# A change to a kernel

A Trainium2 kernel in Tile. Each change is traced through the code before it is run; then its result is given, and at the end why.

## The inputs

From the reference program:

~~~python
D_MODEL = 1024
BATCH = 1
SEQ = 512
DEPTH = 2
DEC_BATCH = 1
DEC_SEQ = 32
PAST_LEN = 512
CHUNK = 64
N_EVEN = (DEPTH + 1) // 2
N_ODD = DEPTH // 2
MIX_WIDTH = D_MODEL
SB_WIDTH = MIX_WIDTH // 2
SB_HEAD_DIM = 64
N_SB_HEADS = SB_WIDTH // SB_HEAD_DIM
SB_SCALE = SB_HEAD_DIM ** -0.5
Q_BLOCK = 128
D_RNN = MIX_WIDTH // 2
N_LRU_BLOCKS = 8
LRU_BLOCK = D_RNN // N_LRU_BLOCKS
CONV_W = 4
LRU_C = 8.0
IN_WIDTH = 3 * SB_WIDTH + 2 * D_RNN
POOL_WINDOWS = (2, 4, 8, 16)
N_POOL_GROUPS = len(POOL_WINDOWS)
POOL_GROUP = D_MODEL // N_POOL_GROUPS
POOL_BUF = max(POOL_WINDOWS) - 1
D_FF = -(-8 * D_MODEL // (3 * 256)) * 256
EPS = 1e-6
kernel_name = "stickbreak_rglru_pool_streaming_step"
_drawn_inputs = setup_inputs
def setup_inputs(seed: int = 0) -> dict:
    key = jax.random.key(seed)
    ks = jax.random.split(key, 32)
    def nrm(k, shape, scale=1.0):
        return jax.random.normal(k, shape, jnp.float32) * scale
    a0 = jax.random.uniform(ks[14], (N_EVEN, D_RNN), jnp.float32, minval=0.9, maxval=0.999) ** (1.0 / LRU_C)
    return {
        "x_prompt": nrm(ks[0], (BATCH, SEQ, D_MODEL)),
        "x_sample": nrm(ks[1], (DEC_BATCH, DEC_SEQ, D_MODEL)),
        "cache_sb_k": nrm(ks[2], (N_EVEN, DEC_BATCH, PAST_LEN, N_SB_HEADS, SB_HEAD_DIM)),
        "cache_sb_v": nrm(ks[3], (N_EVEN, DEC_BATCH, PAST_LEN, N_SB_HEADS, SB_HEAD_DIM)),
        "state_lru_h": nrm(ks[4], (N_EVEN, DEC_BATCH, D_RNN), 0.5),
        "state_lru_conv": nrm(ks[5], (N_EVEN, DEC_BATCH, CONV_W - 1, D_RNN)),
        "state_pool": nrm(ks[6], (N_ODD, DEC_BATCH, POOL_BUF, D_MODEL)),
        "hyb_w_in": nrm(ks[7], (N_EVEN, D_MODEL, IN_WIDTH), D_MODEL ** -0.5),
        "hyb_conv_w": nrm(ks[8], (N_EVEN, CONV_W, D_RNN), CONV_W ** -0.5),
        "hyb_conv_b": nrm(ks[9], (N_EVEN, D_RNN), 0.01),
        "hyb_rg_w": nrm(ks[10], (N_EVEN, N_LRU_BLOCKS, LRU_BLOCK, LRU_BLOCK), LRU_BLOCK ** -0.5),
        "hyb_rg_b": nrm(ks[11], (N_EVEN, D_RNN), 0.01),
        "hyb_ig_w": nrm(ks[12], (N_EVEN, N_LRU_BLOCKS, LRU_BLOCK, LRU_BLOCK), LRU_BLOCK ** -0.5),
        "hyb_ig_b": nrm(ks[13], (N_EVEN, D_RNN), 0.01),
        "hyb_lambda": jnp.log(a0) - jnp.log1p(-a0),
        "hyb_w_out": nrm(ks[15], (N_EVEN, MIX_WIDTH, D_MODEL), MIX_WIDTH ** -0.5),
        "pool_w": nrm(ks[16], (N_ODD, N_POOL_GROUPS, POOL_GROUP, POOL_GROUP), POOL_GROUP ** -0.5),
        "pool_scale": 1.0 + nrm(ks[17], (N_ODD, D_MODEL), 0.1),
        "norm_mix": 1.0 + nrm(ks[18], (DEPTH, D_MODEL), 0.1),
        "norm_ffn": 1.0 + nrm(ks[19], (DEPTH, D_MODEL), 0.1),
        "ffn_gate": nrm(ks[20], (DEPTH, D_MODEL, D_FF), D_MODEL ** -0.5),
        "ffn_up": nrm(ks[21], (DEPTH, D_MODEL, D_FF), D_MODEL ** -0.5),
        "ffn_down": nrm(ks[22], (DEPTH, D_FF, D_MODEL), D_FF ** -0.5),
        "norm_final": 1.0 + nrm(ks[23], (D_MODEL,), 0.1),
    }
def setup_inputs(seed=0):
    import zlib
    import numpy as np
    out = dict(_drawn_inputs(seed))
    spreads = {}
    factors = {'hyb_rg_b': 8.0, 'hyb_ig_b': 8.0}
    for name, (base, spread) in spreads.items():
        noise = np.random.default_rng([zlib.crc32(name.encode()), seed]).standard_normal(out[name].shape)
        drawn = base * np.exp(spread * noise) if base else spread * noise
        out[name] = __import__('jax').numpy.asarray(drawn.astype(out[name].dtype))
    for name, factor in factors.items():
        out[name] = (out[name] * factor).astype(out[name].dtype)
    return out
~~~

## The kernel

This version passes the check below. Parts that the changes do not touch are left out, as marked.

~~~python
import math
from contextlib import ExitStack
import concourse.bass as bass
import concourse.tile as tile
from concourse import mybir
from concourse.masks import make_identity
from concourse._compat import with_exitstack
F32 = mybir.dt.float32
F32R = mybir.dt.float32r
AF = mybir.ActivationFunctionType
ALU = mybir.AluOpType
P = 128
NS, NP = 32, 512
T = NS + NP
HN = T // 2
HALVES = ((0, slice(0, HN)), (1, slice(HN, T)))
LAST = (slice(0, NS + 256), slice(NS + 256, T))
D = 1024
KD = D // P
NH, DH = 8, 64
DR = 512
# ... lines 22 to 28 stand in the diff
    ctx: ExitStack,
    tc: tile.TileContext,
    x_prompt, x_sample, cache_k, cache_v, st_h, st_conv, st_pool,
    w_in, conv_w, conv_b, rg_w, rg_b, ig_w, ig_b, lam, w_out,
    pool_w, pool_scale, norm_mix, norm_ffn, ffn_gate, ffn_up, ffn_down, norm_final,
    y_p, y_s, k_p, v_p, h_p, c_p, pl_p, k_s, v_s, h_s, c_s, pl_s,
):
    nc = tc.nc
# ... lines 37 to 47 stand in the diff
        return f"{s}_{uid[0]}"
    def accp():
        return pacc.tile([P, 2, 512], F32, tag="acc", name=nm("acc"))
# ... lines 51 to 70 stand in the diff
    nosync = mybir.DependencyInfo(mybir.DependencyClass.NoSync, mybir.DependencyReason.DATA)
    phases = [[], []]
    def phase(table):
# ... lines 74 to 77 left out
    def act(*a, **k):
        i = ac.activation(*a, **k).ins
        for p in phases[0]:
            tc.add_manual_dep(i, p.name, nosync, reason="table")
        phases[1].append(i)
    W0 = w_in[0]
# ... lines 84 to 92 stand in the diff
    ident = cst.tile([P, P], F32, name="ident")
    make_identity(nc, ident)
    ones = cst.tile([P, P], F32, name="ones")
    gp.memset(ones, 1.0)
    eps = cst.tile([P, 1], F32, name="eps")
    gp.memset(eps, EPS)
    vec = cst.tile([96, P], F32, name="vec")
    flat = lambda a, r: a.rearrange(r, p=P)
    for r0, n, src in (
# ... lines 102 to 112 left out
    ):
        gp.dma_start(vec[r0 : r0 + n], src)
    m01 = cst.tile([P, NS], F32, name="m01")
# ... lines 116 to 119 left out
    mone = cst.tile([P, NS], F32, name="mone")
    gp.tensor_scalar(mone, m01, -1.0, 1.0, op0=ALU.mult, op1=ALU.add)
    cols0 = cst.tile([P, KD], F32, name="cols0")
    pc = small()
    pe.transpose(pc[:, :KD], gvec, ident[:KD, :KD])
# ... lines 125 to 139 stand in the diff
        for j, (a, b) in enumerate(seq):
            for h, s in parts:
                pe.matmul(ps[:, h, : s.stop - s.start], lhsT=a[:, wi, :], rhs=b[:, s],
                          start=first and j == 0, stop=last and j == 2)
    def gemm_steps(ps, src, xh, xl, order=None, parts=HALVES):
        n = src.shape[0] // P
        step = 8 if n == 8 else n // 2
        w = [None]
        def one(pos, j, i):
            if j == 0:
                w[0] = load_w(src[pos * P : (pos + step) * P, :], step)
            mm3(ps, w[0], i, xh[pos + i], xl[pos + i], pos + j == 0, pos + j == n - 1, parts)
        return [lambda a=(pos, j, i): one(*a)
                for pos in range(0, n, step) for j, i in enumerate(order or range(step))]
# ... lines 154 to 156 left out
    x = big.tile([P, KD, T], F32, name="x")
    def finish_rs(ss, parts):
        rt = s2.tile([P, 8], F32, tag="rt", name=nm("rt"), bufs=1)
        for r, c0, c1 in parts:
            act(rt[r, c0:c1], ss[r, c0:c1], AF.Sqrt, bias=eps[r], scale=1.0 / D)
            ve.reciprocal(rt[r, c0:c1], rt[r, c0:c1])
        return rt
    def spread(r, rt, ts):
        pb = small(), small()
        for t, s in enumerate(ts):
# ... lines 167 to 169 left out
        ac.activation(r[:, ts[0].start : ts[3].stop], pb[0], AF.Copy)
        ac.activation(r[:, ts[4]], pb[1][:, : ts[4].stop - ts[4].start], AF.Copy)
    class Norm:
        def __init__(self, gcol):
            self.gcol = gcol
            self.xh, self.xl = [], []
            self.acc = s2.tile([P, T + NS], F32, tag="nacc", name=nm("nacc"), bufs=1)[:, :T]
        def square(self, k):
            if k == 0:
                ac.activation(self.acc, x[:, k], AF.Square)
            else:
# ... lines 181 to 190 stand in the diff
            self.xl.append(l)
        def add(self, k):
            self.split(k)
            self.square(k)
        def rs_tok(self, parts):
            phase("sqrt_and_others")
            pr = small()
            sl = []
            for r0, c, a in parts:
                o = (slice(r0, r0 + a.shape[1]), c, c + 1)
                pe.matmul(pr[o[0], c : c + 1], lhsT=a, rhs=ones[:, 0:1], start=True, stop=True)
                sl.append(o)
            return finish_rs(pr, [(slice(0, P), 0, 4)] + sl[4:])
        def rs(self):
            r = self.r = s2.tile([P, T], F32, tag="rs", name=nm("rs"), bufs=1)
# ... lines 206 to 216 stand in the diff
                if i == 12:
                    b = fb(12, n)
                    b = b[:, :1088], b[:, 1088:]
                else:
# ... lines 221 to 260 stand in the diff
    n0 = Norm(0)
    for t in range(4):
        for h in range(2):
            px = small(("sm", "z")[h])
            for k in range(4):
                pe.transpose(px[:, P * k : P * (k + 1)], xin[t][:, P * (4 * h + k) : P * (4 * h + k + 1)], ident)
            ve.tensor_copy(x[:, 4 * h : 4 * h + 4, NS + P * t : NS + P * (t + 1)], px.rearrange("p (k s) -> p k s", k=4))
    pxs = small()
    for k in range(KD):
        pe.transpose(pxs[:, NS * k : NS * (k + 1)], xsin[:NS, P * k : P * (k + 1)], ident[:NS, :NS])
    ve.tensor_copy(x[:, :, 0:NS], pxs[:, : NS * KD].rearrange("p (k s) -> p k s", k=KD))
    for k in range(KD):
        n0.split(k, act)
# ... lines 274 to 280 stand in the diff
    ac.activation(junk[:NS], xsin[:NS], AF.Square, accum_out=ss[:NS, 4:5])
    phase("sqrt_and_others")
    rt = finish_rs(ss, [(slice(0, P), 0, 4), (slice(0, NS), 4, 5)])
# ... lines 284 to 291 stand in the diff
        wv = src[0].rearrange("(c two) i o -> two i c o", two=2)
# ... lines 293 to 316 stand in the diff
    ve.tensor_scalar(sp2, sp, 2.0, None, op0=ALU.mult)
    gb = cst.tile([P, 8], F32, name="gb")
    ve.tensor_scalar(gb, cols[:, 68:76], 0.5, None, op0=ALU.mult)
    stt = cst.tile([P, 4, 8], F32, name="stt")
    H, lru = [], []
    for c in range(4):
        ps = accp()
        gemm(ps, W0[:, 1536 + P * c : 1536 + P * (c + 1)], n0.xh, n0.xl)
        U = scr("sA")
        ve.tensor_copy(U[:, 0:3], cols[:, 84 + c : 96 : 4])
        gp.memset(U[:, 35:38], 0.0)
        ve.tensor_mul(U[:, 3:35], ps[:, 0, 0:NS], rs[:, 0:NS])
        ve.tensor_mul(U[:, 38 : 38 + HN - NS], ps[:, 0, NS:HN], rs[:, NS:HN])
        ve.tensor_mul(U[:, 38 + HN - NS : 550], ps[:, 1, :HN], rs[:, HN:])
        Y = scr("sB")
        ve.tensor_scalar(Y[:, :LT], U[:, 0:LT], col(48 + c), col(64 + c), op0=ALU.mult, op1=ALU.add)
        for i in range(1, 4):
            ve.scalar_tensor_tensor(Y[:, :LT], U[:, i : i + LT], col(48 + 4 * i + c), Y[:, :LT],
# ... lines 335 to 349 stand in the diff
    phase("sqrt_and_others")
    for c in range(4):
        a, tr, ti = lru[c]
# ... lines 353 to 359 stand in the diff
        gp.tensor_copy(stt[:, c, 1:2], h[:, NS - 1 : NS])
        H.append(h)
    phase("sigmoid_and_others")
    def states_out():
        pst = small()
# ... lines 365 to 370 left out
        gp.dma_start(c_p[0, 0], sto[2:5])
        gp.dma_start(c_s[0, 0], sto[5:8])
    kraw = [scr("sA"), scr("sB")]
# ... lines 374 to 397 stand in the diff
        r = f[:, ::-1]
        ve.tensor_tensor_scan(r, r, r, 1.0, op0=ALU.mult, op1=ALU.min)
        ve.tensor_mul(w[:, : n - 1], w[:, : n - 1], f[:, 1:n])
    def unit_z(p, i):
        N = P * (i + 1)
        wt, ft = scr("sA"), scr("sB")
        for r in range(2):
            s = slice(64 * r, 64 * r + 64)
            zp = small("z")
            if i:
                (qh, ql), (kh, kl) = parts["q", p], parts["k", p]
                for j, (a, b) in enumerate(((qh, kh), (ql, kh), (qh, kl))):
# ... lines 410 to 413 left out
            act(f, zp[:, :N], AF.Sigmoid, scale=-1.0)
# ... lines 415 to 438 left out
    def k_tok(p):
        pk = small()
        for t in range(4):
            pe.transpose(pk[:, P * t : P * (t + 1)], kT[p][:, NS + P * t : NS + P * (t + 1)], ident)
        ko = big.tile([P, 512], F32, tag="ko", name=nm("ko"))
        ac.activation(ko, pk, AF.Copy)
        nc.sync.dma_start(k_p[0, 0].rearrange("(t p) h d -> p t (h d)", p=P)[:, :, P * p : P * (p + 1)],
                          ko.rearrange("p (t c) -> p t c", t=4))
    def k_smp(p):
        pk = small()
        pe.transpose(pk[:NS, :P], kT[p][:, 0:NS], ident)
        ks = big.tile([P, 512], F32, tag="ko", name=nm("ks"))
        ac.activation(ks[:NS, :P], pk[:NS, :P], AF.Copy)
        nc.sync.dma_start(k_s[0, 0].rearrange("t h d -> t (h d)")[:, P * p : P * (p + 1)], ks[:NS, :P])
    def v_tok(p):
        pk = small()
        for t in range(4):
            pe.transpose(pk[:, P * t : P * (t + 1)], vT[p][:, NS + P * t : NS + P * (t + 1)], ident)
        ac.activation(vtm[:, :, P * p : P * (p + 1)], pk.rearrange("p (t c) -> p t c", t=4), AF.Copy)
    def v_smp(p):
        pk = small()
        pe.transpose(pk[:NS, :P], vT[p][:, 0:NS], ident)
        ac.activation(vsm[:, P * p : P * (p + 1)], pk[:NS, :P], AF.Copy)
# ... lines 462 to 481 stand in the diff
        def v_out(ps):
            v = s2.tile([P, T], F32, tag=("nacc", "nsq")[p % 2], name=nm("v"), bufs=1)
            ve.tensor_mul(half(v[:, :T]), ps[:, :, :HN], rsv)
            vT.append(v)
        return [f for j, out in enumerate((q_out, k_out, v_out))
                for f in steps(W0[:, 512 * j + P * p : 512 * j + P * (p + 1)], n0.xh, n0.xl, out)]
    def steps(src, xh, xl, out, **k):
        ps = []
        def first(f):
            ps.append(accp())
            fs.extend(gemm_steps(ps[0], src, xh, xl, **k))
        fs = []
        def go(j):
            if j == 0:
                first(None)
            fs[j]()
            if j == KD - 1:
                out(ps[0])
        return [lambda j=j: go(j) for j in range(KD)]
    def v_out():
        nc.sync.dma_start(v_p[0, 0].rearrange("(t p) h d -> p t (h d)", p=P), vtm)
        nc.sync.dma_start(v_s[0, 0].rearrange("t h d -> t (h d)"), vsm)
    at = big.tile([P, P], F32, tag="at", name="at")
# ... lines 505 to 513 left out
        for t, sg in ((f, -1.0), (z, 1.0)):
# ... lines 515 to 520 left out
    def sample_t(r, new):
# ... lines 522 to 527 left out
        else:
            for j in range(4):
                pe.transpose(pw[:, P * j : P * (j + 1)], z[:, P * j : P * (j + 1)], ident)
            ac.activation(wt, pw, AF.Copy)
        wts["s", r, new] = wt
    def sample_o(r):
        wt, wn = wts["s", r, 0], wts["s", r, 1]
        po = small()
        pov = po[:, :256]
        hv = lambda ap: ap.rearrange("t (p two d) -> t two p d", two=2, d=64)[:, r]
        for j in range(4):
            pe.matmul(pov, lhsT=wt[:, P * j : P * (j + 1)], rhs=hv(vc[j]), start=j == 0, stop=False)
        pe.matmul(pov, lhsT=wn[:NS, :P], rhs=hv(vsm), start=False, stop=True)
        for p in range(4):
            o = slice(32 * p, 32 * p + 32)
            ve.tensor_copy(at[o, 64 * r : 64 * r + 64], po[o, 64 * p : 64 * p + 64])
    def sample_out():
        pt = small()
        pe.transpose(pt[:, :P], at, ident)
        for p in range(4):
            ac.activation(mh[p][:, 0:NS], pt[:, NS * p : NS * (p + 1)], AF.Copy)
        for p in range(4):
# ... lines 550 to 556 stand in the diff
            ve.scalar_tensor_tensor(t, t, 1.0, g, op0=ALU.add, op1=ALU.mult)
# ... lines 558 to 565 stand in the diff
            ml.append(l)
        return steps(W0[:, 2048 + P * c : 2048 + P * (c + 1)], n0.xh, n0.xl, out)
    def add_x(ps, m):
        ve.tensor_add(half(x[:, m]), half(x[:, m]), ps[:, :, :HN])
# ... lines 570 to 579 stand in the diff
    small_ones = [(4 + 2 * p, cached_k, p) for p in range(4)] + [(20, states_out)]
    us = []
    for p in range(4):
# ... lines 583 to 587 left out
    for z, t, fs, a in sorted(us, key=lambda u: u[0]):
        t = max(z + 8, t, free)
        free = t + 3
        small_ones += [(z, fs[0], *a), (t, fs[1], *a, 0), (t + 1, fs[1], *a, 1), (free, fs[2], *a)]
    small_ones += [(free + 4, sample_out)]
    small_ones.sort(key=lambda e: e[0])
    with tc.manual_schedule(engines={mybir.EngineType.PE}):
        for n, f in enumerate(main):
            f()
            while small_ones and small_ones[0][0] <= n:
                _, g, *a = small_ones.pop(0)
# ... lines 599 to 653 stand in the diff
            (wh, wl), (bh, bl) = st["w"][a], nin.form(b)
            X, Y = st["xy", u][:, 0, :HN], st["xy", u][:, 1, :HN]
            Z = st["z", u][:, :HN] if i else None
            o = (X, Z, X, Y, X, X, Z)[i]
            first = i in (0, 1, 3)
            mms = [m for k in range(4) for m in ((wh[:, u, k], bh[:, k]), (wh[:, u, k], bl[:, k]))]
            mms += [(wl[:, u, k], bh[:, k]) for k in range(4)]
# ... lines 661 to 669 stand in the diff
                ac.activation(pb, X, AF.Copy)
            elif i == 3:
                ve.tensor_tensor(out[:, 0, h0], Y, pa, op=ALU.add)
            elif i == 4:
                ac.activation(pc, X, AF.Copy)
                ve.scalar_tensor_tensor(out[:, 1, h1], Z, -1.0, pc, op0=ALU.mult, op1=ALU.subtract)
            elif i == 5 and u == 0:
                ve.scalar_tensor_tensor(s[:, 1, h0], X, -1.0, nin.r[:, h0], op0=ALU.mult, op1=ALU.mult)
                ve.tensor_mul(s[:, 1, h1], s[:, 1, h1], nin.r[:, h1])
                act(s[:, 1], s[:, 1], AF.Silu)
                ve.tensor_mul(s[:, 1], s[:, 1], nin.r)
            elif i == 5:
                ve.scalar_tensor_tensor(out[:, 1, h0], X, -1.0, s[:, 1, h0], op0=ALU.mult, op1=ALU.mult)
                ve.tensor_mul(out[:, 1, h1], out[:, 1, h1], s[:, 1, h1])
                hidden(out[:, 1], 1)
            elif i == 6:
                ve.tensor_tensor(out[:, 0, h1], Z, pb, op=ALU.add)
                if u == 0:
                    ve.tensor_mul(s[:, 0], s[:, 0], nin.r)
                    act(s[:, 0], s[:, 0], AF.Silu)
                    ve.tensor_mul(s[:, 0], s[:, 0], nin.r)
                else:
# ... lines 692 to 747 stand in the diff
    gp.memset(eyl, 1.0)
    band(eyl, 1, 15)
    for g, win in enumerate(WINDOWS):
        gp.memset(bf[:, g], 1.0 / win)
        gp.memset(bm[:, g], 1.0 / win)
        for c in range(win - 1):
            gp.memset(bf[:, g, c : c + 1], 1.0 / (c + 1))
        band(bf[:, g], win, 0)
        band(bm[:, g], win, 15)
        gp.tensor_sub(bf[:, g], bf[:, g], ident)
        gp.tensor_sub(bm[:, g], bm[:, g], eye)
# ... lines 759 to 770 left out
    def pool_load():
        wb = fb(8, "pw"), fb(9, "pw")
# ... lines 773 to 777 left out
    hist = big.tile([P, P], F32, tag="at", name="hist")[:, :120].rearrange("p (k t) -> p k t", k=KD)
    ptb = []
    def pool_hist(i):
        pw, hraw = pool["w"], pool["hraw"]
        if not i:
            ph = small()
            pe.transpose(ph[:, :120], hraw[:120, :P], ident[:120, :120])
            ve.tensor_copy(hist, ph[:, :120].rearrange("p (t k) -> p k t", k=KD))
            ptb.append(slot("pts"))
        phh = small()
# ... lines 788 to 790 left out
        ac.activation(ptb[0][32:47, 512 * i : 512 * (i + 1)], phh[32:47], AF.Copy)
    pwl = []
# ... lines 793 to 799 stand in the diff
        if m in (1, 2):
            pool_hist(m - 1)
        if m >= 4:
# ... lines 803 to 805 left out
            ac.activation(h, pw[g], AF.Copy)
            pwl.append(rr(pool["lb"][g // 2][:, 512 * (g % 2) : 512 * (g % 2 + 1)]))
            ve.tensor_tensor(pwl[g], pw[g], h.bitcast(F32), op=ALU.subtract)
    n1[0].rs()
    phase("silu_and_others")
    with tc.manual_schedule(engines={mybir.EngineType.PE}):
        ffn(0, n1[0], after0, last=pool_load)
    n2 = n2[0]
    pwh = pool["h"]
    pts = [ptb[0][:, 512 * i : 512 * (i + 1)] for i in range(2)]
    na30 = cst.tile([P, 30], F32, name="na30")
    pst = cst.tile([P, KD, 30], F32, name="pst")
    for o, c0 in ((0, NS - 15), (15, T - 15)):
        ve.tensor_copy(na30[:, o : o + 15], n2.acc[:, c0 : c0 + 15])
# ... lines 820 to 826 stand in the diff
            o = pi[:n, 256 * (k // 2 % 2) : 256 * (k // 2 % 2 + 1)]
            hi, lo = pwh[:, 256 * k : 256 * (k + 1)], pwl[k // 2][:, 256 * (k % 2) : 256 * (k % 2 + 1)]
            for j, (l, r) in enumerate(((n2.xh[k], hi), (n2.xl[k], hi), (n2.xh[k], lo))):
                pe.matmul(o, lhsT=l[:, c : c + n], rhs=r, start=k % 2 == 0 and j == 0, stop=k % 2 == 1 and j == 2)
    def pool_mid(pi, t, i, eng):
        n = TS[t][1]
        o = (pts[i] if t == 5 else ptm[t][:, 512 * i : 512 * (i + 1)])[:n]
        if eng:
            ve.tensor_scalar(o, pi[:n], rt[:n, t : t + 1], None, op0=ALU.mult)
        else:
            ac.activation(o, pi[:n], AF.Copy, scale=rt[:n, t : t + 1])
    def pool_state(hf):
        pq = small()
        for k in range(4):
            pe.transpose(pq[:30, P * k : P * (k + 1)], pst[:, 4 * hf + k, :], ident)
        so = s2.tile([P, 512], F32, tag="wt", name=nm("so"))
        ac.activation(so[:30], pq[:30], AF.Copy, scale=rt[:30, 6:7])
        gp.dma_start(pl_s[0, 0][:, 512 * hf : 512 * (hf + 1)], so[0:15])
        gp.dma_start(pl_p[0, 0][:, 512 * hf : 512 * (hf + 1)], so[15:30])
    n3 = Forms(16 + 8)
    def pool_out(m):
# ... lines 848 to 860 left out
        for h, pp in enumerate((pa, pb)):
            xs = x[:, m, h * HN : (h + 1) * HN]
            ve.scalar_tensor_tensor(xs, pp[:, :HN], col(40 + m), xs, op0=ALU.mult, op1=ALU.add)
        n3.add(m)
    with tc.manual_schedule(engines={mybir.EngineType.PE}):
        ps = [(small(), 0), (small("z"), 0), (small("z"), 0)]
        for t in range(3):
            pool_in(ps[t][0], t, 0)
            if t == 2:
                rt = n2.rs_tok([(0, j, a2[:, c : c + n]) for j, (c, n) in enumerate(TS)] + [(0, 6, na30)])
        for t in range(3):
            pool_mid(ps[t][0], t, 0, t % 2)
        todo = [(3, 0), (4, 0), (5, 0), (0, 1), (1, 1), (2, 1), (3, 1), (4, 1), (5, 1)]
        for j, (t, i) in enumerate(todo):
            if j % 2 == 0:
                pa = accp()
            pool_in(pa[:, j % 2], t, i)
            if j % 2:
                for b, (t, i) in enumerate(todo[j - 1 : j + 1]):
# ... lines 880 to 882 left out
            if j == 7:
                pool_out(1)
# ... lines 885 to 892 stand in the diff
                pool_state(m == 6)
            prods.pop(0)()
        prods.pop(0)()
        prods.pop(0)()
        n3.rs()
        phase("silu_and_others")
        for f in prods:
# ... lines 900 to 902 left out
    fin = {}
    def after1(m, h):
        s = LAST[h]
# ... lines 906 to 912 stand in the diff
        if m == 0:
            ac.activation(acc[:, :n0], xs, AF.Square)
        else:
            ac.activation(acc[:, n0 : 2 * n0], xs, AF.Square)
            if not last:
                ve.tensor_add(acc[:, :n0], acc[:, :n0], acc[:, n0 : 2 * n0])
        xg = fb(m, "xg")[:, :n0]
        if last:
            ve.tensor_scalar(xg, xs, col(32 + m), None, op0=ALU.mult)
        else:
            ac.activation(xg, xs, AF.Copy, scale=col(32 + m))
        pt = small()
        if last:
            if h == 0:
                phase("sqrt_and_others")
            pr = small()
            rt = s2.tile([P, 8], F32, tag="rt", name=nm("rt"), bufs=1)
            for i, (c, n, _, _) in enumerate(outs[h]):
# ... lines 931 to 935 left out
        for i, (c, n, _, _) in enumerate(outs[h]):
# ... lines 937 to 962 left out
def kernel(**inputs):
# ... lines 964 to 970 left out
    for name in _INS:
        a = _np.ascontiguousarray(inputs[name])
        arrays[f"in_{name}_dram"] = a
        args.append(nc.dram_tensor(f"in_{name}_dram", a.shape, _mybir.dt.from_np(a.dtype), kind="ExternalInput").ap())
    for i, (shape, dtype) in enumerate(_OUTS):
        dt = _mybir.dt.from_np(_np.dtype(dtype))
        args.append(nc.dram_tensor(f"out_{i}_dram", shape, dt, kind="ExternalOutput").ap())
# ... lines 978 to 981 left out
~~~

## The check

Each version is built for the chip and then run in the instruction-level simulator with its race detector on. The run must end, and the outputs must be finite and agree with the reference within bounds. A version can fail by a data race, a semaphore race, a deadlock, NaN or inf, wrong values, a read of memory that it has not written, or a refusal by the build. The simulator fills memory that was never written with NaN and refuses most reads of bytes that still belong to an earlier tile. Tile gives a tile its slot at its first write; tiles of one tag take their slots in the order in which the code first writes them, while other ready work may be reordered; a deadlock over slots is found when the kernel is built.

## Change 1, to the kernel above

~~~diff
--- before.py
+++ after.py
@@ -22,7 +22,6 @@
 DFF = 2816
 EPS = 1e-6
 LT = 547
-WD = 1096
 WINDOWS = (2, 4, 8, 16)
 @with_exitstack
 def kernel_body(
@@ -37,11 +36,16 @@
     ve, ac, gp, pe = nc.vector, nc.scalar, nc.gpsimd, nc.tensor
     cst = ctx.enter_context(tc.tile_pool(name="cst", bufs=1))
     big = ctx.enter_context(tc.tile_pool(name="big", bufs=1))
-    wp = ctx.enter_context(tc.tile_pool(name="wp", bufs=16))
-    sc = ctx.enter_context(tc.tile_pool(name="sc", bufs=3))
     s2 = ctx.enter_context(tc.tile_pool(name="s2", bufs=2))
     pacc = ctx.enter_context(tc.tile_pool(name="pacc", bufs=2, space=bass.MemoryType.PSUM))
     psm = ctx.enter_context(tc.tile_pool(name="psm", bufs=2, space=bass.MemoryType.PSUM))
+    def opened(name, side, bufs=1):
+        guard = tc.tile_pool(name=name, bufs=bufs, side=side, reuse_waits="tile")
+        return guard, guard.__enter__()
+    lg, lp = opened("lp", "left")
+    hg, hp = opened("hp", "right")
+    wg, wp = opened("wp", "right", 3)
+    sg, sc = opened("sc", "right", 3)
     uid = [0]
     def nm(s):
         uid[0] += 1
@@ -51,20 +55,8 @@
     def small(t="sm"):
         return psm.tile([P, 512], F32, tag=t, name=nm(t))
     def scr(t="sA"):
-        return sc.tile([P, WD], F32, tag=t, name=nm(t), bufs=3 if t == 'sA' else 2)
-    def slot(n):
-        return wp.tile([P, WD], F32, tag="w", name=nm(n))
-    held = {}
-    def pair(n, i, j, w=T):
-        if (n, i) not in held:
-            held[n, i] = slot(n)
-        return held[n, i][:, 548 * j : 548 * j + w]
-    def hh_(i, n, w=T):
-        return big.tile([P, 548], F32, tag=f"hh{i}", name=nm(n))[:, :w]
-    def hl_(i, n, w=T):
-        return big.tile([P, 548], F32, tag=f"hl{i}", name=nm(n))[:, :w]
-    def fb(i, n):
-        return big.tile([P, 2176 if i == 12 else 1088], F32, tag=f"fb{i}", name=nm(n))
+        return sc.tile([P, SW[0]], F32, tag=t, name=nm(t))
+    SW = [1024]
     rr = lambda ap: ap.bitcast(F32R)
     def half(ap):
         return ap.rearrange("p (a b) -> p a b", a=2)
@@ -84,9 +76,9 @@
     xin = []
     for t in range(4):
         xt = scr(("sA", "sA", "sA", "sB", "sB")[t])
-        nc.sync.dma_start(xt[:, :D], x_prompt[0, P * t : P * (t + 1), :])
-        xin.append(xt[:, :D])
-    xsin = scr("sB")[:, :D]
+        nc.sync.dma_start(xt, x_prompt[0, P * t : P * (t + 1), :])
+        xin.append(xt)
+    xsin = scr("sB")
     nc.sync.dma_start(xsin[:NS], x_sample[0])
     gvec = cst.tile([KD, P], F32, name="gvec")
     ac.dma_start(gvec, norm_mix[0].rearrange("(k p) -> k p", p=P))
@@ -125,15 +117,14 @@
     ve.tensor_copy(cols0, pc[:, :KD])
     cols = cst.tile([P, 96], F32, name="cols")
     col = lambda i: cols[:, i : i + 1] if i >= KD else cols0[:, i : i + 1]
-    def split_w(raw, n):
-        hi, lo = slot("whi")[:, :n], slot("wlo")[:, :n]
-        ac.activation(rr(hi), raw, AF.Copy)
-        ve.tensor_tensor(rr(lo), raw, hi, op=ALU.subtract)
-        return rr(hi), rr(lo)
     def load_w(src, nk):
-        raw = slot("raw")[:, : nk * P]
-        nc.sync.dma_start(raw.rearrange("p (k m) -> p k m", m=P), src.rearrange("(k p) m -> p k m", p=P))
-        return [w.rearrange("p (k m) -> p k m", m=P) for w in split_w(raw, nk * P)]
+        raw = wp.tile([P, 8, P], F32, tag="raw", name=nm("raw"))
+        nc.sync.dma_start(raw[:, :nk], src.rearrange("(k p) m -> p k m", p=P))
+        hi = wp.tile([P, 8, P], F32R, tag="whi", name=nm("whi"))
+        ac.activation(hi[:, :nk], raw[:, :nk], AF.Copy)
+        lo = wp.tile([P, 8, P], F32R, tag="wlo", name=nm("wlo"))
+        ve.tensor_tensor(lo[:, :nk], raw[:, :nk], hi[:, :nk].bitcast(F32), op=ALU.subtract)
+        return hi, lo
     def mm3(ps, w, wi, xh, xl, first, last, parts):
         wh, wl = w
         seq = [(wh, xh), (wh, xl), (wl, xh)]
@@ -181,10 +172,11 @@
                 t = s2.tile([P, T + NS], F32, tag="nsq", name=nm("nsq"), bufs=1)[:, :T]
                 ac.activation(t, x[:, k], AF.Square)
                 ve.tensor_add(self.acc, self.acc, t)
+        def tiles(self, k):
+            return [lp.tile([P, T], F32R, tag=f"x{p}{k}", name=nm("x" + p)) for p in "hl"]
         def split(self, k, f=None):
             g = col(self.gcol + k)
-            b = fb(k, "xs")
-            h, l = rr(b[:, :T]), rr(b[:, T:])
+            h, l = self.tiles(k)
             (f or ac.activation)(h, x[:, k], AF.Copy, scale=g)
             ve.scalar_tensor_tensor(l, x[:, k], g, h.bitcast(F32), op0=ALU.mult, op1=ALU.subtract)
             self.xh.append(h)
@@ -206,11 +198,15 @@
             ts = [slice(P * t, min(T, P * (t + 1))) for t in range(5)]
             rt = self.rs_tok([(0, t, self.acc[:, s]) for t, s in enumerate(ts)])
             spread(r, rt, ts)
+    class Norm2(Norm):
+        def tiles(self, k):
+            b = fb(k, "xs")
+            return rr(b[:, :T]), rr(b[:, T:])
     class Forms(Norm):
         names = ("b11", "n1", "n2", "b21", "t3", "t4", "b22")
         def __init__(self, gcol):
             super().__init__(gcol)
-            self.f = {}
+            self.f, self.d = {}, {}
         def form(self, n):
             if n not in self.f:
                 i = 2 * self.names.index(n)
@@ -221,40 +217,39 @@
                     b = fb(i, n), fb(i + 1, n)
                 self.f[n] = [rr(t).rearrange("p (k c) -> p k c", k=4) for t in b]
             return self.f[n]
-        def put(self, n, j, src, scale=1.0):
-            h, l = self.form(n)
-            h, l = h[:, j], l[:, j]
-            ac.activation(h, src, AF.Copy, scale=scale)
-            if isinstance(scale, float) and scale == 1.0:
+        def put(self, n, j, src, scale=None):
+            h, l = [t[:, j] for t in self.form(n)]
+            if scale is None:
+                ac.activation(h, src, AF.Copy)
                 ve.tensor_tensor(l, src, h.bitcast(F32), op=ALU.subtract)
             else:
+                ac.activation(h, src, AF.Copy, scale=scale)
                 ve.scalar_tensor_tensor(l, src, scale, h.bitcast(F32), op0=ALU.mult, op1=ALU.subtract)
         def add(self, k):
             j, g = k % 4, col(self.gcol + k)
             x0, x1 = x[:, k, :HN], x[:, k, HN:]
-            if k == 0:
-                self.d = slot("d")[:, : 4 * HN].rearrange("p (k c) -> p k c", k=4)
-            d = self.d[:, j]
             if k < 4:
+                if j % 2 == 0:
+                    b = sc.tile([P, 3 * HN], F32, tag="sA", name=nm("d"))
+                    self.d[j], self.d[j + 1] = b[:, :HN], b[:, HN : 2 * HN]
+                d = self.d[j]
                 self.put("b11", j, x0, g)
                 ve.tensor_tensor(d, x0, x1, op=ALU.subtract)
                 self.put("n1", j, d, g)
             else:
-                g0 = col(self.gcol + j)
-                t, q, r, w = self.tmp()
+                d, g0 = self.d[j], col(self.gcol + j)
+                b = scr("sB")
+                t, q, r = [b[:, HN * i : HN * (i + 1)] for i in range(3)]
                 ac.activation(t, x1, AF.Copy, scale=g)
                 ve.scalar_tensor_tensor(q, d, g0, t, op0=ALU.mult, op1=ALU.add)
                 self.put("n2", j, q, -1.0)
                 self.put("b21", j, x0, g)
                 ve.scalar_tensor_tensor(r, x[:, j, HN:], g0, t, op0=ALU.mult, op1=ALU.subtract)
                 self.put("t3", j, r, -1.0)
-                ve.scalar_tensor_tensor(w, x0, g, q, op0=ALU.mult, op1=ALU.subtract)
-                self.put("t4", j, w, -1.0)
+                ve.scalar_tensor_tensor(q, x0, g, q, op0=ALU.mult, op1=ALU.subtract)
+                self.put("t4", j, q, -1.0)
                 self.put("b22", j, t)
             self.square(k)
-        def tmp(self):
-            b = slot("fd")[:, : 4 * HN].rearrange("p (k c) -> p k c", k=4)
-            return [b[:, i] for i in range(4)]
     warm = accp()
     for i in range(6):
         pe.matmul(warm[:, 0, :P], lhsT=ones, rhs=ones, start=True, stop=True)
@@ -274,7 +269,7 @@
     pc = small()
     pe.transpose(pc[:, :96], vec, ident[:96, :96])
     ve.tensor_copy(cols, pc[:, :96])
-    junk = slot("junk")[:, :D]
+    junk = scr("sB")
     ss = cst.tile([P, 8], F32, name="ss")
     for t in range(4):
         ac.activation(junk, xin[t], AF.Square, accum_out=ss[:, t : t + 1])
@@ -284,8 +279,7 @@
     rs = s2.tile([P, T], F32, tag="rs", name="rs0", bufs=1)
     spread(rs, rt, [slice(NS + P * t, NS + P * (t + 1)) for t in range(4)] + [slice(0, NS)])
     rsv = half(rs)
-    kb = fb(10, "kc")
-    kcs = [kb[:, 512 * i : 512 * (i + 1)] for i in range(2)]
+    kcs = [lp.tile([P, 512], F32, tag=f"kc{i}", name=nm("kc")) for i in range(2)]
     bdr, bdi = [t.rearrange("p (c o) -> p c o", c=4) for t in kcs]
     for t, src in ((bdr, rg_w), (bdi, ig_w)):
         gp.memset(t, 0.0)
@@ -293,24 +287,24 @@
         gp.dma_start(t[0:64, :, 0:64], wv[0])
         gp.dma_start(t[64:128, :, 64:128], wv[1])
     sp = cst.tile([P, 4], F32, name="sp")
-    lp = cst.tile([P, 4], F32, name="lp")
+    lq_ = cst.tile([P, 4], F32, name="lq_")
     ly = cst.tile([P, 4], F32, name="ly")
     ly2 = cst.tile([P, 4], F32, name="ly2")
     lam4 = cols[:, 76:80]
     phase("exp_and_others")
-    ac.activation(lp, lam4, AF.Abs)
-    act(lp, lp, AF.Exp, scale=-1.0)
-    ve.tensor_scalar(ly, lp, 2.0, None, op0=ALU.add)
+    ac.activation(lq_, lam4, AF.Abs)
+    act(lq_, lq_, AF.Exp, scale=-1.0)
+    ve.tensor_scalar(ly, lq_, 2.0, None, op0=ALU.add)
     ve.reciprocal(ly, ly)
-    ve.tensor_mul(ly, ly, lp)
+    ve.tensor_mul(ly, ly, lq_)
     ve.tensor_mul(ly2, ly, ly)
-    ve.tensor_scalar(lp, ly2, 1.0 / 17, 1.0 / 15, op0=ALU.mult, op1=ALU.add)
+    ve.tensor_scalar(lq_, ly2, 1.0 / 17, 1.0 / 15, op0=ALU.mult, op1=ALU.add)
     for n in (13, 11, 9, 7, 5, 3, 1):
-        ve.tensor_mul(lp, lp, ly2)
-        ve.tensor_scalar(lp, lp, 1.0 / n, None, op0=ALU.add)
-    ve.tensor_mul(lp, lp, ly)
+        ve.tensor_mul(lq_, lq_, ly2)
+        ve.tensor_scalar(lq_, lq_, 1.0 / n, None, op0=ALU.add)
+    ve.tensor_mul(lq_, lq_, ly)
     ve.tensor_scalar(ly2, lam4, -1.0, 0.0, op0=ALU.mult, op1=ALU.max)
-    ve.scalar_tensor_tensor(sp, lp, 2.0, ly2, op0=ALU.mult, op1=ALU.add)
+    ve.scalar_tensor_tensor(sp, lq_, 2.0, ly2, op0=ALU.mult, op1=ALU.add)
     spm4 = cst.tile([P, 4], F32, name="spm4")
     ve.tensor_scalar(spm4, sp, -4.0, None, op0=ALU.mult)
     sp2 = cst.tile([P, 4], F32, name="sp2")
@@ -335,15 +329,15 @@
                                     op0=ALU.mult, op1=ALU.add)
         gp.tensor_copy(stt[:, c, 2:5], U[:, 547:550])
         gp.tensor_copy(stt[:, c, 5:8], U[:, 32:35])
-        tr = pair("gh", c, 0, 548)
-        ti = hl_(c, "ti", 548)
+        tr = hp.tile([P, 548], F32, tag=f"hh{4 + c}", name=nm("tr"))
+        ti = hp.tile([P, 548], F32, tag=f"hl{c}", name=nm("ti"))
         for bd, dst, gi in ((bdr, tr, 0), (bdi, ti, 4)):
             for s, e in ((0, 274), (274, LT)):
                 pg = small("z" if s else "sm")
                 pe.matmul(pg[:, : e - s], lhsT=bd[:, c, :], rhs=Y[:, s:e], start=True, stop=True)
                 act(dst[:, s:e], pg[:, : e - s], AF.Tanh, bias=gb[:, gi + c : gi + c + 1], scale=0.5)
         ve.scalar_tensor_tensor(ti[:, :LT], ti[:, :LT], 1.0, Y[:, :LT], op0=ALU.add, op1=ALU.mult)
-        a = hh_(c, "a", 548)
+        a = hp.tile([P, 548], F32, tag=f"hh{c}", name=nm("a"))
         act(a[:, :LT], tr[:, :LT], AF.Exp, bias=spm4[:, c : c + 1], scale=spm4[:, c : c + 1])
         act(tr[:, :LT], tr[:, :LT], AF.Tanh, bias=sp2[:, c : c + 1], scale=sp2[:, c : c + 1])
         lru.append((a, tr, ti))
@@ -353,7 +347,7 @@
         act(tr[:, :LT], tr[:, :LT], AF.Sqrt, scale=0.25)
         ve.scalar_tensor_tensor(tr[:, :LT], a[:, :LT], 1.0, tr[:, :LT], op0=ALU.add, op1=ALU.mult)
         gp.tensor_mul(ti[:, :LT], ti[:, :LT], tr[:, :LT])
-        h = pair("gh", c, 1)
+        h = hp.tile([P, T], F32, tag=f"hl{4 + c}", name=nm("H"))
         ve.tensor_tensor_scan(h[:, 0:NS], a[:, 0:NS], ti[:, 0:NS], col(80 + c), op0=ALU.mult, op1=ALU.add)
         ve.tensor_tensor_scan(h[:, NS:], a[:, 35:LT], ti[:, 35:LT], 0.0, op0=ALU.mult, op1=ALU.add)
         gp.tensor_copy(stt[:, c, 0:1], h[:, T - 1 : T])
@@ -374,24 +368,22 @@
     for t in range(4):
         nc.sync.dma_start(kraw[t // 2][:, 512 * (t % 2) : 512 * (t % 2 + 1)],
                           cache_k[0, 0, P * t : P * (t + 1)].rearrange("t h d -> t (h d)"))
-    vb = [fb(8 + t, "vc") for t in range(2)]
-    vc = [vb[t // 2][:, 512 * (t % 2) : 512 * (t % 2 + 1)] for t in range(4)]
+    vc = [lp.tile([P, 512], F32, tag=f"vc{t}", name=nm("vc")) for t in range(4)]
     for t in range(4):
         nc.sync.dma_start(vc[t], cache_v[0, 0, P * t : P * (t + 1)].rearrange("t h d -> t (h d)"))
     kcT = []
-    kcb = [kb, fb(11, "kc")]
     def cached_k(p):
         pk = small()
         for t in range(4):
             o = 512 * (t % 2) + P * p
             pe.transpose(pk[:, P * t : P * (t + 1)], kraw[t // 2][:, o : o + P], ident)
-        kc = kcb[p // 2][:, 512 * (p % 2) : 512 * (p % 2 + 1)]
+        kc = lp.tile([P, 512], F32, tag=f"kc{p}", name=nm("kc"))
         ac.activation(kc, pk, AF.Copy)
         kcT.append(kc)
-    mh = [rr(hh_(p, "mh")) for p in range(4)]
-    ml = [rr(hl_(p, "ml")) for p in range(4)]
-    vtm = fb(12, "vtm")[:, :2048].rearrange("p (t c) -> p t c", t=4)
-    vsm = big.tile([NS, 512], F32, tag="vsm", name="vsm")
+    mh = [hp.tile([P, T], F32R, tag=f"hh{p}", name=nm("mh")) for p in range(4)]
+    ml = [hp.tile([P, T], F32R, tag=f"hl{p}", name=nm("ml")) for p in range(4)]
+    vtm = lp.tile([P, 2048], F32, tag="vtm", name="vtm").rearrange("p (t c) -> p t c", t=4)
+    vsm = lp.tile([NS, 512], F32, tag="vsm", name="vsm")
     qT, kT = [], []
     def stick(w, f):
         n = w.shape[1]
@@ -462,20 +454,21 @@
     vT = []
     parts = {}
     def split_in(name, p, t):
-        b = slot(name)
-        h, l = rr(b[:, :512]), rr(b[:, 548 : 548 + 512])
+        i = 4 if name == "q" else 6
+        h = hp.tile([P, 512], F32R, tag=f"hh{i}", name=nm(name + "h"))
+        l = hp.tile([P, 512], F32R, tag=f"hh{i + 1}", name=nm(name + "l"))
         ac.activation(h, t[:, NS:T], AF.Copy)
         ve.tensor_tensor(l, t[:, NS:T], h.bitcast(F32), op=ALU.subtract)
         parts[name, p] = h, l
     def qkv(p):
         pq, pk, pv = accp, accp, accp
         def q_out(ps):
-            q = pair("qk", p, 0)
+            q = hp.tile([P, T], F32, tag=f"hh{8 + p}", name=nm("q"))
             ve.scalar_tensor_tensor(half(q[:, :T]), ps[:, :, :HN], DH ** -0.5, rsv, op0=ALU.mult, op1=ALU.mult)
             qT.append(q)
             split_in("q", p, q)
         def k_out(ps):
-            k = pair("qk", p, 1)
+            k = hp.tile([P, T], F32, tag=f"hl{8 + p}", name=nm("k"))
             ve.tensor_mul(half(k[:, :T]), ps[:, :, :HN], rsv)
             kT.append(k)
             split_in("k", p, k)
@@ -550,7 +543,7 @@
             ve.tensor_tensor(ml[p][:, 0:NS], pt[:, NS * p : NS * (p + 1)], mh[p][:, 0:NS].bitcast(F32), op=ALU.subtract)
     def gate(c):
         def out(ps):
-            g = pair("gh", c, 0)
+            g = hp.tile([P, T], F32, tag=f"hh{4 + c}", name=nm("G"))
             ve.tensor_mul(half(g), ps[:, :, :HN], rsv)
             t = s2.tile([P, T], F32, tag=("nacc", "nsq")[c % 2], name=nm("gt"), bufs=1)
             ac.activation(t, g, AF.Square, scale=0.044715 ** 0.5)
@@ -558,8 +551,8 @@
             act(t, t, AF.Tanh, scale=(2.0 / math.pi) ** 0.5)
             ve.scalar_tensor_tensor(t, t, 1.0, g, op0=ALU.add, op1=ALU.mult)
             ve.scalar_tensor_tensor(t, t, 0.5, H[c], op0=ALU.mult, op1=ALU.mult)
-            h = rr(pair("mhl", c, 0))
-            l = rr(pair("mhl", c, 1))
+            h = hp.tile([P, T], F32R, tag=f"hh{4 + c}", name=nm("mh"))
+            l = hp.tile([P, T], F32R, tag=f"hl{4 + c}", name=nm("ml"))
             ac.activation(h, t, AF.Copy)
             ve.tensor_tensor(l, t, h.bitcast(F32), op=ALU.subtract)
             mh.append(h)
@@ -570,10 +563,9 @@
     n1 = []
     def mix_out(m):
         def out(ps):
-            if m == 0:
-                n1.append(Forms(16))
             add_x(ps, m)
-            n1[0].add(m)
+            if m > 1:
+                n1[0].add(m)
         return steps(w_out[0][:, P * m : P * (m + 1)], mh, ml, out, order=(4, 5, 6, 0, 1, 2, 7, 3))
     main = [f for p in range(4) for f in qkv(p)] + [f for c in range(4) for f in gate(c)]
     main += [f for pair in zip(mix_out(0), mix_out(1)) for f in pair]
@@ -599,55 +591,73 @@
                 g(*a)
     assert not small_ones
     v_out()
+    lg.__exit__(None, None, None)
+    lp2 = ctx.enter_context(tc.tile_pool(name="lp2", bufs=1, side="left", reuse_waits="tile"))
+    def fb(i, n):
+        return lp2.tile([P, 2176 if i == 12 else 1088], F32, tag=f"fb{i}", name=nm(n))
+    n1.append(Forms(16))
+    n1[0].add(0)
+    n1[0].add(1)
     for m in range(2, KD):
         for f in mix_out(m):
             f()
-    PAIRS = DFF // P // 2
+    for guard in (sg, wg, hg):
+        guard.__exit__(None, None, None)
+    hp = ctx.enter_context(tc.tile_pool(name="hp2", bufs=1, side="right", reuse_waits="tile"))
+    sc = ctx.enter_context(tc.tile_pool(name="sc2", bufs=3, side="right", reuse_waits="tile"))
+    sl = ctx.enter_context(tc.tile_pool(name="sl", bufs=17, side="right", reuse_waits="tile"))
+    SW[0] = 2 * T
+    def slot(n):
+        return sl.tile([P, 1024], F32, tag="w", name=nm(n))
+    def split_w(raw):
+        hi = sl.tile([P, 1024], F32R, tag="w", name=nm("whi"))
+        ac.activation(hi, raw, AF.Copy)
+        lo = sl.tile([P, 1024], F32R, tag="w", name=nm("wlo"))
+        ve.tensor_tensor(lo, raw, hi.bitcast(F32), op=ALU.subtract)
+        return hi, lo
     def left_sides(l, fp):
-        v = lambda ap: ap[:, :1024].rearrange("p (u k m) -> p u k m", u=2, k=4)
-        raw = {}
-        def load(n, i, kh, more=None):
-            t = raw[n] = slot(n)[:, :1024]
-            for j, (i, kh) in enumerate([(i, kh)] + ([more] if more else [])):
+        v = lambda ap: ap.rearrange("p (u k m) -> p u k m", u=2, k=4)
+        raw, out = {}, {}
+        def load(n, *blocks):
+            t = raw[n] = slot(n)
+            for b, (i, kh) in enumerate(blocks):
                 f = 2 * fp + i
                 for u, src in enumerate((ffn_gate, ffn_up)):
                     w = src[l][512 * kh : 512 * (kh + 1), P * f : P * (f + 1)].rearrange("(k p) m -> p k m", p=P)
-                    if j:
+                    if b:
                         gp.dma_start(v(t)[:, u], w, accum_op=ALU.add)
                     else:
                         nc.sync.dma_start(v(t)[:, u], w)
         def add(n, a, b):
-            t = raw[n] = slot(n)[:, :1024]
+            t = raw[n] = slot(n)
             ve.tensor_add(t, raw[a], raw[b])
-        out = {}
         def split(n):
-            out[n] = [v(w) for w in split_w(raw[n], 1024)]
-        load("t1", 1, 0, (1, 1))
-        load("a11", 0, 0)
-        load("t3", 1, 0, (0, 0))
+            out[n] = [v(w) for w in split_w(raw[n])]
+        load("t1", (1, 0), (1, 1))
+        load("a11", (0, 0))
+        load("t3", (1, 0), (0, 0))
         split("a11")
         split("t1")
         add("t2", "t1", "a11")
         split("t2")
-        load("a12", 0, 1)
+        load("a12", (0, 1))
         split("a12")
         add("t4", "t2", "a12")
         split("t3")
-        load("a22", 1, 1)
+        load("a22", (1, 1))
         split("a22")
         split("t4")
         return out
     ORDER = (("a11", "b11"), ("t1", "n1"), ("t2", "n2"), ("a12", "b21"), ("t3", "t3"), ("a22", "t4"), ("t4", "b22"))
-    def strassen(l, nin, fp, hh, hl):
+    def strassen(l, nin, fp, hid):
         st = {}
         def product(i, u):
             if i == 0 and u == 0:
                 st["w"] = left_sides(l, fp)
-                st["s"] = scr("sB")[:, : 2 * T].rearrange("p (f c) -> p f c", f=2)
-                st["u"] = scr("sB")[:, : 2 * T].rearrange("p (f c) -> p f c", f=2)
+                st["s"], st["u"] = [scr("sB").rearrange("p (f c) -> p f c", f=2) for _ in range(2)]
             if i == 0:
                 st["xy", u] = accp()
-                st["abc", u] = scr("sA")[:, : 3 * HN].rearrange("p (i c) -> p i c", i=3)
+                st["abc", u] = sc.tile([P, 3, HN], F32, tag="sA", name=nm("abc"))
             if i == 1:
                 st["z", u] = small("z")
             a, b = ORDER[i]
@@ -661,9 +671,8 @@
             for n, (lt, r) in enumerate(mms):
                 pe.matmul(o, lhsT=lt, rhs=r, start=first and n == 0, stop=n == 11, skip_group_check=True)
             pa, pb, pc = [st["abc", u][:, j] for j in range(3)]
-            out = st["u" if u else "s"]
+            s, out = st["s"], st["u" if u else "s"]
             h0, h1 = slice(0, HN), slice(HN, T)
-            s = st["s"]
             if i == 0:
                 ac.activation(pa, X, AF.Copy)
             elif i == 2:
@@ -692,56 +701,63 @@
                     ve.tensor_mul(out[:, 0], out[:, 0], s[:, 0])
                     hidden(out[:, 0], 0)
         def hidden(t, i):
-            a, b = rr(hh_(st["at"] + i, "hh")), rr(hl_(st["at"] + i, "hl"))
+            f = 2 * fp + i
+            a, b = [hp.tile([P, T], F32R, tag=f"h{p}{f % 4}", name=nm("h" + p)) for p in "hl"]
             ac.activation(a, t, AF.Copy)
             ve.tensor_tensor(b, t, a.bitcast(F32), op=ALU.subtract)
-            hh[st["at"] + i], hl[st["at"] + i] = a, b
-        st["at"] = 2 * (fp - hh["fp0"])
+            hid[f] = a, b
         return [lambda i=i, u=u: product(i, u) for i in range(7) for u in range(2)]
-    GROUPS = (1, 2, 2, 2, 2, 2)
+    PAIRS = DFF // P // 2
     def ffn(l, nin, after, first=None, last=None):
-        fp = 0
-        for gi, n in enumerate(GROUPS):
-            if first and not gi:
-                hh, hl = first
-            else:
-                hh, hl = {"fp0": fp}, {}
-                for i in range(n):
-                    for step in strassen(l, nin, fp + i, hh, hl):
-                        step()
-            final = gi == len(GROUPS) - 1
-            if final and last:
-                last()
+        hid = first or {}
+        def down(fs, final):
             ws = []
-            for f in range(2 * n):
-                raw = slot("raw")[:, :D]
-                nc.sync.dma_start(raw, ffn_down[l][P * (2 * fp + f) : P * (2 * fp + f + 1), :])
-                ws.append(split_w(raw, D))
+            for f in fs:
+                raw = slot("raw")
+                nc.sync.dma_start(raw, ffn_down[l][P * f : P * (f + 1), :])
+                ws.append([w.rearrange("p (m c) -> p m c", c=P) for w in split_w(raw)])
             for h in (0, 1) if l and final else (None,):
                 for m in range(KD):
-                    ps = accp()
-                    parts = HALVES if h is None else ((h, LAST[h]),)
-                    for f in range(2 * n):
-                        mm3(ps, [w.rearrange("p (m c) -> p m c", c=P) for w in ws[f]], m, hh[f], hl[f], f == 0, f == 2 * n - 1, parts)
-                    if h is None:
-                        add_x(ps, m)
-                    else:
-                        xs = x[:, m, LAST[h]]
-                        ve.tensor_add(xs, xs, ps[:, h, : LAST[h].stop - LAST[h].start])
+                    for hf, s in (HALVES if h is None else ((h, LAST[h]),)):
+                        n = s.stop - s.start
+                        ps = (accp()[:, 0] if final else small())[:, :n]
+                        fs_ = [f for f in fs if f % 2] + [f for f in fs if not f % 2]
+                        for i, f in enumerate(fs_):
+                            (wh, wl), (a, b) = ws[fs.index(f)], hid[f]
+                            for j, (lt, r) in enumerate(((wh, a), (wh, b), (wl, a))):
+                                pe.matmul(ps, lhsT=lt[:, m], rhs=r[:, s], start=i == 0 and j == 0,
+                                          stop=i == len(fs) - 1 and j == 2)
+                        xs = x[:, m, s]
+                        ve.tensor_add(xs, xs, ps)
                     if final:
                         after(m, h)
-            fp += n
+        due = []
+        for fp in range(PAIRS):
+            if fp or not first:
+                prods = strassen(l, nin, fp, hid)
+                for f in prods[:4]:
+                    f()
+                if due:
+                    down(due, False)
+                    due = []
+                for f in prods[4:]:
+                    f()
+            if fp % 2 == 0:
+                due = sorted(f for f in hid if f // 2 in (fp - 1, fp))
+        if last:
+            last()
+        down(due, True)
     BW = HN - NS - P
     NL = 512 - P - 3 * BW
     TS = [(NS, P)] + [(NS + P - 15 + BW * t, P) for t in range(3)] + [(T - NL - 15, NL + 15), (0, NS)]
-    bm = big.tile([P, 4 * BW], F32, name="bm").rearrange("p (g c) -> p g c", g=4)
-    bf = big.tile([P, 512], F32, name="bf").rearrange("p (g c) -> p g c", g=4)
+    bm = hp.tile([P, 4 * BW], F32, name="bm").rearrange("p (g c) -> p g c", g=4)
+    bf = hp.tile([P, 512], F32, name="bf").rearrange("p (g c) -> p g c", g=4)
     bl = big.tile([P, 512], F32, tag="ko", name="bl")[:, : 4 * (NL + NS)].rearrange("p (g c) -> p g c", g=4)
     def band(o, win, off):
         n = o.shape[1]
         gp.affine_select(o, o, pattern=[[1, n]], compare_op=ALU.is_ge, fill=0.0, base=off, channel_multiplier=-1)
         gp.affine_select(o, o, pattern=[[-1, n]], compare_op=ALU.is_ge, fill=0.0, base=win - 1 - off, channel_multiplier=1)
-    eye = big.tile([P, P], F32, tag="vsm", name="eye")[:, :BW]
+    eye = big.tile([P, P], F32, name="eye")[:, :BW]
     gp.memset(eye, 1.0)
     band(eye, 1, 15)
     eyl = cst.tile([P, NL], F32, name="eyl")[: NL + 15]
@@ -793,7 +809,7 @@
     n2 = []
     def after0(m, *_):
         if m == 0:
-            n2.append(Norm(8))
+            n2.append(Norm2(8))
             pool["h"] = rr(fb(12, "pwh")[:, :2048])
             pool["lb"] = fb(10, "pwl"), fb(11, "pwl")
         n2[0].add(m)
@@ -820,7 +836,7 @@
         gp.tensor_mul(pst[:, :, o : o + 15], x[:, :, c0 : c0 + 15],
                       cols[:, 8:16].unsqueeze(2).to_broadcast([P, KD, 15]))
     a2 = n2.acc
-    ptm = [scr(("sA", "sA", "sA", "sB", "sB")[t]) for t in range(5)]
+    ptm = [slot("ptm") for t in range(5)]
     def pool_in(pi, t, i):
         c, n = TS[t]
         for k in range(4 * i, 4 * i + 4):
@@ -885,8 +901,8 @@
         pool_mid(pa[:, 0], 5, 1, 0)
         pool_out(2)
         pool_out(3)
-        first = {"fp0": 0}, {}
-        prods = strassen(1, n3, 0, *first)
+        first = {}
+        prods = strassen(1, n3, 0, first)
         for m in range(4, KD):
             pool_out(m)
             if m in (4, 6):
@@ -906,7 +922,7 @@
         n0 = s.stop - s.start
         if m == 0:
             fin["acc"] = s2.tile([P, T + NS], F32, tag=("nacc", "nsq")[h], name=nm("facc"), bufs=1)
-            fin["y"] = [scr(t)[:, :D] for t in ("sA", "sA", "sB")]
+            fin["y"] = [slot("y") for _ in range(3)]
         acc, y = fin["acc"], fin["y"]
         xs = x[:, m, s]
         last = m == KD - 1
~~~

### Trace

1. The diff in order, judgement withheld.
 - `WD` goes. `wp` and `sc` become scoped right-side pools beside new `lp` and `hp`, and `scr` has width `SW[0]`, 1024 and later 1088.
 - `load_w` uses tags `raw`, `whi`, `wlo` with 3 slots each.
 - `Norm.tiles` takes xh/xl from `lp`; `Norm2` takes them from `fb`.
 - `Forms.add` keeps `d` in two `sA` tiles, uses an `sB` temporary, and writes t4 in place over `q`.
 - `junk`, `kcs`, `vc`, `vtm`, `vsm`, a/tr/ti, H, q/k, G and mh/ml move to `sc`, `lp` or `hp`.
 - `n1` is made after `v_out`, once `lg` has closed; `lp2` then carries `fb`.
 - `sg`, `wg`, `hg` close. `hp2`, `sc2` and `sl` open, `sl` with one tag `w` of 17 slots of [P, 1024].
 - `left_sides` and `split_w` draw from `sl`.
 - `ffn` now calls `down` between `prods[:4]` and `prods[4:]` of the next pair, on `small()` banks.
 - bm/bf, eye, `ptm`, `n2` and the final `y` tiles change home.

2. Input scratch. `xin` takes `sA` three times and `sB` once, `xsin` a second `sB`, and `junk = scr("sB")` a third. Each tag has three slots, and `SW[0]` is 1024 = D, so every slice fits. The junk tile is written only by activations and needs no earlier content. Closed.

3. `load_w` with nk = 8 writes all eight blocks. A shorter load fills `[:, :nk]` only, and `mm3` indexes `wi` below `step`, which equals nk. The hi tile is F32R written by activation, and the subtraction reads its F32 view, which is legal on VectorE. No unwritten block is read.

4. Does closing `lg` strand a reader? The code order is `v_out()`, then `lg.__exit__`, then `fb` tiles from `lp2`. n0.xh/xl serve the `gemm` calls of the first `for c` loop, before `main`, and the qkv and gate steps, all in `main`; vc, kc, vtm and vsm are read before or inside `v_out`. mh/ml live in `hp`, closed only after the `mix_out` loop. `mix_out(0)` and `mix_out(1)` ran earlier with `if m > 1`, and their adds follow as `n1[0].add(0)` and `n1[0].add(1)`. The `reuse_waits="tile"` argument names waits per tile. Nothing printed reads a closed tile.

5. `Forms.add`: for k = 0 a tile b gives d[0], d[1]; for k = 2 another gives d[2], d[3]. For k = 4 to 7 the code reads `self.d[j]`, j = 0 to 3, so all were written. The in-place `q` is read by `put("n2", …)` first; the overwrite follows in program order and Tile tracks it. For n1, two `sA` tiles are held beside one free slot. For n3, abc for u = 0 takes the third `sA`; abc for u = 1 comes after `pool_out(5)`, whose add(5) is the last reader of the first d tile. It closes.

6. Tag `w` in `left_sides`, counted in write order: t1, a11, t3 (3 raws), a11 hi/lo, t1 hi/lo, t2, t2 hi/lo, a12, a12 hi/lo, t4, t3 hi/lo, a22, a22 hi/lo, t4 hi/lo. That is 21 tiles: 7 raws and 14 halves. The raws die by the splits and adds. Each half covers both u values, so it lives until `product(i, 1)`. Can the 21 pass through 17 slots alone? The 14 halves plus the raws in flight are relieved by products 0 and 1, which need only a11 and t1, written early. This part flows.

7. Now `down` between products. `prods` is ordered by i and then u, so `prods[:4]` is products 0 and 1 for u = 0, 1. They use `ORDER[0]` = a11 and `ORDER[1]` = t1. After them the halves of t2, a12, t3, a22 and t4 still have readers in `prods[4:]`: 5 × 2 = 10 slots.

8. Size of `due`, first trips. At fp = 0, `hid` holds f = 0, 1, so `due` is [0, 1]. At fp = 1, `down([0, 1], False)` runs; fp % 2 is 1, so `due` stays []. At fp = 2 nothing is due beforehand; afterwards the pairs in (1, 2) give `due` = [2, 3, 4, 5]. At fp = 3, `down` runs with four f. The same recurs at fp = 5, 7 and 9. The last `due`, after fp = 10, is four f but runs with no left sides pending.

9. Slots at fp = 1: 10 + raw0, hi0, lo0 = 13; raw0 goes, 12; raw1, hi1, lo1 = 15. Fits within 17.

10. Slots at fp = 3: 10 held. After f = 2, hi/lo stay: 12. After f = 3: 14. After f = 4: 16. For f = 5, `raw = slot("raw")` takes the 17th. `split_w` then asks for `hi` with no slot free. raw of f = 5 cannot go, since `lo` reads it and comes after `hi`.

11. Can another tile be released first? The down halves: for every m the loop `for i, f in enumerate(fs_)` runs through all four f into one `ps`, and `lt[:, m]` is read up to m = 7. So hi/lo of f = 2, 3, 4 are held until matmuls at m = 7. Even m = 0 needs f = 5; `fs_` = [3, 5, 2, 4] places it second. The ten left halves: their next readers are `prods[4:]`, traced after `down`.

12. Could the engine run product 2 ahead of `down`? `ffn(0, n1[0], after0, last=pool_load)` stands inside `with tc.manual_schedule(engines={mybir.EngineType.PE})`, which keeps TensorE in the written order, and the Trainium skill states that matmuls start and complete in program order. Could `down`'s weights be written before t4's halves? `left_sides` is called whole in `product(0, 0)`, before `down`, and tiles of one tag get first writes in code order. So all ten halves hold slots when hi of f = 5 asks.

13. The cycle: hi of f = 5 waits for a slot; every occupied slot waits for a matmul in or after `down`; the first m of `down` waits for hi of f = 5. The need is 10 + 8 = 18 halves at least, against 17 slots.

14. Remaining places. `small()` in `down` leaves the two `pacc` slots to xy, and `z` is another tag. `hid` tags `f % 4`: at fp = 3 f = 6, 7 reuse 2, 3 in products 5 and 6, after `down` read them. `ptm` takes five slots and pts one, leaving 11; a11, t1 and t2 halves still fit before `ptm` is released. Space late on: fb 60928, sl 69632, sc2 9792 + 13056, hp2 17408 + 1792 + 2048, x 17408, in all 192064 bytes, and about 18 KB for visible big, cst and s2 tiles. That is close to about 208 KiB, but some tiles stand in left-out lines, so the total is not formed.

15. Weighing: the space sum is tight but undecided. The slot cycle at fp = 3 of the first FFN follows on every schedule that keeps the written PE order and tag order, and it is met while the kernel is built. The forecast is a deadlock over tag `w`.

Verdict before the run: it deadlocks (chance of passing: 11 in 100).

### Result

The version deadlocked.

~~~text
DeadlockException: Deadlock detected!
Tile pw_976_7292 (needed by I-7294, InstDMACopy from kernel.py::791) is waiting for a slot of tag 'fb8' of pool 'lp2' (bufs=1); all of that tag's slots are held by t3_450_2945.
Tile pw_977_7293 (needed by I-7296, InstDMACopy from kernel.py::791) is waiting for a slot of tag 'fb9' of pool 'lp2' (bufs=1); all of that tag's slots are held by t3_451_2946.
Tile whi_639_4373 (needed by I-4374, InstActivation from kernel.py::614) is waiting for a slot of tag 'w' of pool 'sl' (bufs=17); all of that tag's slots are held by raw_638_4371, whi_608_4267, whi_611_4274, whi_614_4280, whi_617_4287, whi_619_4291, whi_630_4355, whi_633_4361, whi_636_4367, wlo_609_4269, wlo_612_4276, wlo_615_4282, wlo_618_4289, wlo_620_4293, wlo_631_4357, wlo_634_4363, wlo_637_4369.
If the tiles on a line above must be live at the same time, raise bufs= for their tag or give some of them another tag.
  line 994, in kernel: with _tile.TileContext(nc, schedule_with_timeline_sim=True) as tc:
~~~

## Trying a fix

Steps 7 to 13 found it. `whi_639_4373` is hi of f = 5; tag `w` (bufs=17) holds `raw_638_4371`, ten left halves (608 to 620) and six `down` halves (630 to 637). `for f in prods[:4]:` leaves too many left halves; more products must precede `down`. The `fb8` and `fb9` lines only follow from the stall.

~~~diff
--- before.py
+++ after.py
@@ -736,10 +736,10 @@
             if fp or not first:
                 prods = strassen(l, nin, fp, hid)
-                for f in prods[:4]:
+                for f in prods[:8]:
                     f()
                 if due:
                     down(due, False)
                     due = []
-                for f in prods[4:]:
+                for f in prods[8:]:
                     f()
             if fp % 2 == 0:
~~~

Products 2 and 3 now release t2 and a12 before `down`, so six left halves remain. Four `down` weights peak at 6 + 6 + raw, hi, lo = 15 of 17 slots. `hidden` writes begin at `prods[10]`, so `hid` tags are still read before reuse, and `small()` shares no tag with xy or z. No memory is added. The remaining risk is the pool phase, where `ptm` and pts hold six slots; it was not reached by this run. Chance of passing: 70 in 100.

The patched version passed the check.

The run confirms that tag `w` no longer deadlocks and that the check finds no second fault behind it, the space total and pool phase included; it was not run on a chip. The patch cures the fault. It gives up part of the placement: `down` now follows product 3. The forecast's "`hidden` writes begin at `prods[10]`" is false: the first is in `prods[11]`, product 5 with u = 1. No other place needs mending.

## Why change 1 failed

Tile gives a slot at a tile's first write, in code order within a tag, and holds it until the tile's last access, read or write, is past. TensorE work placed between two readers in the written PE order must fit beside every tile already written that the later reader still needs. The starting kernel kept to this: it ran all products of a group before it loaded that group's down weights, so no left half was waiting when the down halves were written.

On a chip. The build stops while the instructions are being ordered, so no program exists and nothing reaches a chip.

The trace in hindsight. Steps 10 to 13 decided it, and the deadlock came at the tile that they name. Step 13 is loose in one clause: the slot of raw of f = 5 waits for `lo`, as step 10 says, and not for a matmul; the cycle stands all the same. Steps 7 to 9 hold in their counts. The run settles that the written PE order and the tag order hold as step 12 assumed. The space sum of step 14, left open because it rested on left-out lines, is settled by the patched version, which changes no pool size and passed.

To carry over. When a consumer is moved between products that share one slot tag, count the tiles already written for the products still to come plus the newcomer's, at its largest batch rather than its first. Here the first batch of two blocks fitted and the batch of four did not.
